# A change to a kernel

A Trainium2 kernel in raw Bass. Each change is traced through the code before it is run; then its result is given, and at the end why.

## The inputs

From the reference program:

~~~python
D_MODEL = 1024
BATCH = 1
SEQ = 512
DEPTH = 1
CTX_LEN = 256
GRID_W = 64
EPS = 1e-6
HEAD_DIM = 64
ROPE_THETA = 10000.0
ATT_HEADS = 8
ATT_KV_HEADS = 2
ATT_GROUP = ATT_HEADS // ATT_KV_HEADS
WINDOW = 128
ATT_BLOCK = 128
ATT_Q_W = ATT_HEADS * HEAD_DIM
ATT_KV_W = ATT_KV_HEADS * HEAD_DIM
SSM_HEADS = 8
SSM_HEAD_DIM = 64
SSM_INNER = SSM_HEADS * SSM_HEAD_DIM
SSM_GROUPS = 2
SSM_STATE = 64
SSM_CONV = 3
SSM_CHUNK = 128
SSM_BC_W = SSM_GROUPS * SSM_STATE
SSM_XBC_W = SSM_INNER + 2 * SSM_BC_W
DT_MIN = 0.001
DT_MAX = 0.1
FNET_GROUPS = 8
FNET_GROUP_DIM = 64
FNET_WIDTH = FNET_GROUPS * FNET_GROUP_DIM
SCONV_WIDTH = 512
SCONV_K = 3
N_BRANCHES = 4
BRANCH_W = 512
IN_SIZES = (ATT_Q_W, ATT_KV_W, ATT_KV_W, SSM_INNER, SSM_XBC_W, 2 * SSM_HEADS, FNET_WIDTH, 3 * SCONV_WIDTH)
IN_PROJ_W = sum(IN_SIZES)
N_EXPERTS = 32
N_EXPERT_GROUPS = 8
EXPERTS_PER_GROUP = N_EXPERTS // N_EXPERT_GROUPS
TOP_K = 2
D_EXPERT = 512
EXPERT_BLOCK = 128
~~~

The reference program's inputs, by name, type and shape:

~~~text
x: float32 [1, 512, 1024]
c: float32 [1, 1024]
ctx: float32 [1, 256, 1024]
c_ctx: float32 [1024]
norm1_w: float32 [1, 1024]
norm2_w: float32 [1, 1024]
w_ada: float32 [1, 1024, 6144]
b_ada: float32 [1, 6144]
w_in: float32 [1, 1024, 4112]
attn_sink: float32 [1, 8]
ssm_conv_w: float32 [1, 3, 768]
ssm_conv_b: float32 [1, 768]
ssm_dt_bias: float32 [1, 2, 8]
ssm_a_log: float32 [1, 2, 8]
ssm_d: float32 [1, 8]
ssm_norm_w: float32 [1, 512]
sconv_w: float32 [1, 3, 512]
w_gate: float32 [1, 1024, 4096]
b_gate: float32 [1, 4096]
w_branch: float32 [1, 4, 512, 1024]
w_o: float32 [1, 1024, 1024]
w_router: float32 [1024, 32]
router_bias: float32 [32]
moe_w1: float32 [1, 32, 1024, 512]
moe_w3: float32 [1, 32, 1024, 512]
moe_w2: float32 [1, 32, 512, 1024]
final_norm_w: float32 [1024]
~~~

## The kernel

This version passes the check below. Parts that the changes do not touch are left out, as marked.

~~~python
from contextlib import ExitStack
import numpy as np
import concourse.bass as bass
from concourse import mybir
F32 = mybir.dt.float32
FR = mybir.dt.float32r
I32 = mybir.dt.int32
U32 = mybir.dt.uint32
ALU = mybir.AluOpType
ACT = mybir.ActivationFunctionType
AX = mybir.AxisListType
P = 128
D, KD = 1024, 8
S, NCH = 512, 4
SC, NCC = 256, 2
EPS = 1e-6
NEG = -1.0e30
HD = 64
NE, NG, EPG = 32, 8, 4
BLK = 128
MAXB = 2 * S // BLK + NE - 1
UNIT = 4096
TILE = 1024
RING, HI_RING = 5, 3
PAIRS = (MAXB + 1) // 2
NTAB = 2 * PAIRS + 2
C_ID, C_LE, C_GE, C_LT, C_GT, C_ONE, C_PERM, C_BD, C_MASK = 0, 128, 256, 384, 512, 640, 768, 896, 1152
C_N = C_MASK + 7 * 128
Q_G1, Q_G2, Q_GF, Q_BADA, Q_BG, Q_CW, Q_CB, Q_SW, Q_SN, Q_C, Q_EPS, Q_EPS4, Q_ZERO, Q_IOTA, Q_DUMP, Q_DST = (
    0, 8, 16, 24, 72, 104, 122, 128, 140, 144, 160, 161, 162, 163, 164, 165)
Q_N = 173
R_DTB, R_ALOG, R_D, R_SINK, R_RB, R_IE, R_IG, R_IB = 0, 16, 32, 40, 48, 80, 112, 120
R_N = 248
MIX_ORDER = (3, 2, 0, 1)
def timeline():
    t = [("mod01",), ("ssq",), ("ssqc",), ("mod", 0), ("v",), ("dt",), ("vc",)]
    macc = 0
    def tile(*jobs):
        nonlocal t, macc
        t += jobs
        if macc and macc % 4 == 0:
            t += [("mod", macc // 4)]
        if macc < 32:
            t += [("macc", macc)]
        macc += 1
    for m in range(6):
        tile(("xbc", m), ("xbcc", m))
    tile(("k",), ("kc",))
    for m in range(4):
        tile(("fu", m), *([("rot", 0)] if m == 0 else []))
    t += [("dec",)]
    for m in range(4):
        tile(("q", m), *([("rot", m)] if m else []))
    for m in range(4):
        tile(("cg", m), *([("rot", 4)] if m == 0 else []))
        tile(("sx", m))
        tile(("bg", m))
    for i in range(4):
        tile(("zk", i))
    t += [("macc", 31), ("mod", 8)] + [("z", c) for c in range(NCH)]
    t += [("xtr", c) for c in (4, 5, 0, 1, 2, 3)] + [("btr", 0), ("btr", 1)]
    t += [("V", 0), ("V", 1), ("F", 0), ("V", 2), ("F", 1), ("V", 3), ("F", 2), ("F", 3)]
    ssm = [("st", d, k) for k in range(5) for d in range(2)]
    for c in range(NCH):
        for g in range(2):
            ssm += [("G", c, g), ("seg", c, g, 0), ("seg", c, g, 1), ("yoff", c, g), ("y", c, g)]
    ssm += [("ynorm",)] + [("ytr", c) for c in range(NCH)]
    n_att = 32 + 3
    point = att_step = 0
    def side():
        nonlocal point, att_step
        out = []
        if (point % 2 == 0 or point % 8 == 7) and att_step < n_att:
            h = att_step
            att_step += 1
            if h < 32:
                out.append(("S", h))
            if 0 <= h - 2 < 32:
                out.append(("T", h - 2))
            if 0 <= h - 3 < 32:
                out.append(("O", h - 3))
        elif ssm:
            out.append(ssm.pop(0))
        point += 1
        return out
    for i, n in enumerate(MIX_ORDER):
        if i == 3:
            t += ssm
            ssm = []
        for d in range(8):
            t += [("gate", n, d)] + side() + side() + [("proj", n, d)] + side() + side()
    t += [("wo", d) for d in range(8)]
    t += [("ssq2",), ("rt",), ("rtt",)] + [("h2tr", c) for c in range(NCH)] + [("cnt",), ("tab",), ("bexp",)]
    return t
def tile_of(s):
    k = s[0]
    if k in ("xbc", "xbcc"):
        return "xbc", s[1]
    if k in ("k", "kc", "v", "vc"):
        return (k[0],)
    if k in ("fu", "q", "cg", "sx", "bg", "zk", "gate", "wo", "macc"):
        return s
    if k == "proj":
        return "branch", s[1], s[2] // 2
    return None
def tile_order():
    order, last = [], {}
    for s in timeline():
        x = tile_of(s)
        if x is not None:
            if x not in last:
                order.append(x)
            last[x] = s
    return order, last
ROT3 = {"xbc", "xbcc", "k", "kc", "dt", "v", "vc", "fu", "q", "rot", "cg", "sx", "bg", "wo"}
def bank_plan(steps):
    used, plan, rot, alt = {}, {}, 0, 0
    for s in steps:
        k = s[0]
        if k in ROT3:
            b = rot % 3
            rot += 1
        elif k == "gate":
            b = s[2] % 2
        elif k == "proj":
            b = 2
        elif k == "S":
            b = 3
        elif k == "h2tr":
            b = 3 + s[1] % 2 * 2
        elif k in ("V", "T"):
            b = 5
        elif k in ("xtr", "btr", "F"):
            b = 3
        elif k == "ssq2" or s == ("mod", 0):
            b = 0
        elif k in ("ssqc", "rtt"):
            b = 1
        elif k == "ssq":
            b = 3
        elif k in ("ynorm", "mod01", "macc", "zk"):
            continue
        elif k == "z":
            b = 3 + s[1]
        elif k == "rt":
            b = 7
        elif k == "cnt":
            b = 2
        elif k == "tab":
            b = 2
        else:
            b = 7
        used[b] = used.get(b, 0) + 1
        plan[s] = (b, used[b])
    return plan
def head(h):
    blk, g, j = h // 8, (h // 4) % 2, h % 4
    if blk == 0:
        return blk, g, j, [0, 1, 4, 5], 3 * P
    keys = [4, 5] + [c for c in (blk - 1, blk, blk + 1) if c < NCH]
    return blk, g, j, keys, 0
def hd_index(h):
    return h // 4 % 2 * 4 + h % 4
def chunk_cols(c):
    return c * P if c < NCH else S + 2 + (c - NCH) * P
class Tally:
    def __init__(self, eng):
        self.eng, self.count, self.last = eng, {}, None
    def __call__(self, sem, value=None):
        n = self.count.get(sem.name, 0) + 1 if value is None else value
        self.count[sem.name] = n
        self.last = (sem, n)
        return sem, 1
    def settle(self):
        if self.last:
            self.eng.wait_ge(*self.last)
            self.last = None
def build(nc, xT, ctxT, adaw, stream, consts, cossin, dft, cols, rows, wdt, wrt, w1, w3, w2, h2d, ybuf, outT):
    ctx = ExitStack()
    BASE = 16512
    def at(name, off, shape, dt=F32):
        return nc.alloc_sbuf_tensor_at(name, shape, dt, offset=BASE + off)
    ring = at("ring", 0, [P, RING, TILE])
    ring_lo = at("ring_lo", 0, [P, RING, TILE], FR)
    ring_hi = at("ring_hi", RING * TILE * 4, [P, HI_RING, TILE], FR)
    Hhi = at("Hhi", 32768, [P, KD, S], FR)
    Hlo = at("Hlo", 177344, [P, KD, S], FR)
    ada = [at(f"ada{i}", o, [P, UNIT]) for i, o in enumerate((32768, 73728, 90112, 177344))]
    Hx = at("Hx", 141504, [P, KD, S])
    hcx = at("hcx", 157888, [P, KD, SC])
    hchi = at("hchi", 118976, [P, KD, SC], FR)
    hclo = at("hclo", 49152, [P, KD, SC], FR)
    mhi = at("mhi", 32768, [P, KD, S], FR)
    mlo = at("mlo", 49152, [P, KD, S], FR)
    dftm = at("dftm", 49152, [P, 2, NCH, S])
# ... lines 196 to 198 left out
    V = at("V", 65536, [P, 2, NCH * 256])
    E = at("E", 65536, [P, 2, S])
# ... lines 201 to 205 left out
    PT = at("PT", 73728 + 7680, [P, 640])
# ... lines 207 to 228 left out
    H = at("H", 177344, [P, KD, S])
    CT = at("CT", 193728, [P, C_N])
    o = 193728 + C_N * 4
    def up(n):
        return (n + 31) // 32 * 32
    QC = at("QC", o, [P, Q_N]); o += up(Q_N * 4)
    RW = at("RW", o, [P, R_N]); o += up(R_N * 4)
    WDT = at("WDT", o, [P, KD, 16]); o += up(512)
    rsx = at("rsx", o, [P, S]); macc = at("macc", o, [P, S]); mtmp = at("mtmp", o, [P, S]); o += up(2048)
    rsc = at("rsc", o, [P, SC]); o += up(1024)
    mods = at("mods", o, [P, 48, 2]); o += up(384)
    A1 = at("A1", o, [P, KD, 2]); o += up(64)
    half = at("half", o, [P, 56]); o += up(224)
    sil = at("sil", o, [P, 16]); o += up(64)
    dtv = at("dtv", o, [P, 6, 16]); o += up(384)
    dta = at("dta", o, [P, 6, 16]); o += up(384)
    ea = at("ea", o, [P, 16]); o += up(64)
# ... lines 246 to 255 left out
    WR = at("WR", m0, [P, KD, NE]); m0 += 1024
# ... lines 257 to 288 left out
    gat = at("gat", 0, [P, 2, NCH, D])
    fin = at("fin", 32768, [P, NCH, D])
    sq3 = at("sq3", 49152, [P, KD, S])
    x2 = at("x2", 98304, [P, KD, S])
    psum = ctx.enter_context(nc.psum_tensor("psum", [P, 8, 512], F32))
    def bk(b, n=1):
        return psum[:, b:b + n, :].rearrange("p b n -> p (b n)")
    steps = timeline()
    plan = bank_plan(steps)
    full = [ctx.enter_context(nc.semaphore(f"bank_full{i}")) for i in range(8)]
    empty = [ctx.enter_context(nc.semaphore(f"bank_read{i}")) for i in range(8)]
    def sem(name):
        return ctx.enter_context(nc.semaphore(name))
    x_in, c_in, const_in, cs_in, dft_in, small_in = map(sem, "x_in c_in const_in cs_in dft_in small_in".split())
    tile_in = [sem(f"tile_in{i}") for i in range(RING)]
    ada_in = [sem(f"ada_in{i}") for i in range(4)]
    hi_ready, lo_ready, hhi_ready, hlo_ready, zk_done, mhi_ready, mlo_ready = map(
        sem, "hi_ready lo_ready hhi_ready hlo_ready zk_done mhi_ready mlo_ready".split())
    wdt_in, macc_ready = sem("wdt_in"), sem("macc_ready")
    x_again, wr_in = sem("x_again"), sem("wr_in")
    dve_c, act_c, pool_c = sem("dve_chain"), sem("act_chain"), sem("pool_chain")
    sq_ready, std_ready, silu_e, sil_ready, prep_ready = map(sem, "sq_ready std_ready silu_e sil_ready prep_ready".split())
    hm_ready, h_ready, padz = map(sem, "hm_ready h_ready padz".split())
    conv_done, tanh_done, xbc_ready, rope_ready = map(sem, "conv_done tanh_done xbc_ready rope_ready".split())
# ... lines 313 to 321 left out
    y_out, gat_in, h2_out, tab_ready = sem("y_out"), [sem(f"gat_in{c}") for c in range(NCH)], sem("h2_out"), sem("tab_ready")
    xr_in = [sem(f"xr_in{j}") for j in range(2)]
    fin_ready, fT_full, x2_ready, sq3_ready, ssq3_full, std3, out_ready, out_done, lg_ready, slot_ready = map(
        sem, "fin_ready fT_full x2_ready sq3_ready ssq3_full std3 out_ready out_done lg_ready slot_ready".split())
    x1_done, sq2_ready, h2_pre, h2_ready, half_ready = map(sem, "x1_done sq2_ready h2_pre h2_ready half_ready".split())
    rexp, rt_ready, asg_ready, bex_ready, route_done, brow_done, h2t_done = map(sem, "rexp rt_ready asg_ready bex_ready route_done brow_done h2t_done".split())
    order, last_use = tile_order()
    raw_index = {x: i for i, x in enumerate(order)}
    whole = {("v",)} | {x for x in order if x[0] in ("macc", "branch")}
    split_tiles = [x for x in order if x not in whole]
    split_index = {x: i for i, x in enumerate(split_tiles)}
    split_at = {}
    for s_ in timeline():
        x_ = tile_of(s_)
        if x_ in split_index and x_ not in [tile_of(q_) for q_ in split_at]:
            if split_index[x_] + 2 < len(split_tiles):
                split_at[s_] = split_index[x_] + 2
    def place(x):
        return ring[:, raw_index[x] % RING, :]
    def hi_place(x):
        return ring_hi[:, split_index[x] % HI_RING, :]
    def lo_place(x):
        return ring_lo[:, raw_index[x] % RING, :]
    def arrived(eng, x):
        i = raw_index[x]
        eng.wait_ge(tile_in[i % RING], 16 * (i // RING + 1))
    def released(eng, x):
        s = last_use[x]
        if s[0] == "macc":
            eng.wait_ge(macc_ready, s[1] + 1)
        elif s[0] == "zk" and s[1] < 3:
            eng.wait_ge(zk_done, s[1] + 1)
        else:
            job_full(eng, ("z", 3) if s[0] == "zk" else s)
    def job_full(eng, s):
        b, n = plan[s]
        eng.wait_ge(full[b], n)
    def job_read(eng, s):
        b, n = plan[s]
        eng.wait_ge(empty[b], n)
    def claim(eng, s):
        b, n = plan[s]
        if n > 1:
            eng.wait_ge(empty[b], n - 1)
        return b
    st_chunk = ([4, 5, 0, 1, 2, 3], [5, 4, 3, 2, 1, 0])
# ... lines 368 to 372 left out
    def _(sp):
        sp.dma_start(QC[:, :], cols).then_inc(small_in, 16)
        sp.dma_start(RW[:, :], rows).then_inc(small_in, 16)
        sp.dma_start(ada[0][:, :], adaw[0]).then_inc(ada_in[0], 16)
        sp.dma_start(ada[1][:, :], adaw[1]).then_inc(ada_in[1], 16)
        sp.dma_start(Hx[:, :, :], xT).then_inc(x_in, 16)
        sp.dma_start(CT[:, :], consts).then_inc(const_in, 16)
        sp.dma_start(ada[2][:, :], adaw[2]).then_inc(ada_in[2], 16)
        sp.dma_start(hcx[:, :, :], ctxT).then_inc(c_in, 16)
        sp.dma_start(ada[3][:, :], adaw[3]).then_inc(ada_in[3], 16)
        sp.dma_start(WDT[:, :, :], wdt).then_inc(wdt_in, 16)
        for i, x in enumerate(order):
            if i >= RING:
                released(sp, order[i - RING])
            sp.dma_start(place(x), stream[i]).then_inc(tile_in[i % RING], 16)
            if x == ("xbc", 0):
                sp.dma_start(cs[:, :, :], cossin).then_inc(cs_in, 16)
            if x == ("fu", 2):
                job_full(sp, ("kc",))
                sp.dma_start(dftm[:, :, :, :], dft).then_inc(dft_in, 16)
        job_full(sp, ("gate", MIX_ORDER[-1], 7))
        sp.dma_start(H[:, :, :], xT).then_inc(x_again, 16)
        job_full(sp, ("proj", MIX_ORDER[-1], 7))
# ... lines 396 to 420 left out
    def _(pe):
        def mm(out, lhsT, rhs, start, stop):
            return nc.tensor.matmul(out, lhsT, rhs, start=start, stop=stop)
        ID = CT[:, C_ID:C_ID + P]
        def three(out, w_hi, w_lo, h_hi, h_lo, start, stop):
            mm(out, w_hi, h_hi, start, False)
            mm(out, w_hi, h_lo, False, False)
            return mm(out, w_lo, h_hi, False, stop)
        def split_there(x):
            pe.wait_ge(hi_ready, split_index[x] + 1)
            pe.wait_ge(lo_ready, split_index[x] + 1)
        def project(s, cols, x, ctx_side):
            b = claim(pe, s)
            hi, lo = hi_place(x), lo_place(x)
            h_hi, h_lo = (hchi, hclo) if ctx_side else (Hhi, Hlo)
            for k in range(KD):
                ins = three(bk(b)[:, 0:cols], hi[:, k * P:k * P + P], lo[:, k * P:k * P + P], h_hi[:, k, :], h_lo[:, k, :],
                            k == 0, k == KD - 1)
            return ins.then_inc(full[b], 1)
        for s in steps:
            k0 = s[0]
            if k0 in ("ssq", "ssqc"):
                if k0 == "ssq":
                    pe.wait_ge(const_in, 16)
                b = claim(pe, s)
                n = S if k0 == "ssq" else SC
                for k in range(KD):
# ... lines 448 to 450 left out
                    else:
                        pe.wait_ge(sq_ready, KD + k // 2 + 1)
                        rhs = sq[:, KD + k // 2, (k % 2) * SC:(k % 2) * SC + SC]
                    ins = mm(bk(b)[:, 0:n], CT[:, C_ONE:C_ONE + P], rhs, k == 0, k == KD - 1)
                ins.then_inc(full[b], 1)
            elif k0 == "mod" and s[1]:
                b = claim(pe, s)
                pe.wait_ge(macc_ready, 4 * s[1])
                for j in range(4):
                    ins = mm(bk(b)[:, 2 * j:2 * j + 2], macc[:, j * P:j * P + P], CT[:, C_ONE:C_ONE + 2], True, True)
                ins.then_inc(full[b], 1)
            elif k0 in ("mod01", "mod"):
                b = plan[("mod", 0)][0]
                units = (0, 1) if k0 == "mod01" else (2, 3)
                if k0 == "mod01":
                    pe.wait_ge(sil_ready, 1)
                for u in units:
                    pe.wait_ge(ada_in[u], 16)
                    for j in range(4):
                        o = (u * 4 + j) * 2
                        for k in range(KD):
                            ins = mm(bk(b)[:, o:o + 2], ada[u][:, k * S + j * P:k * S + j * P + P],
                                     sil[:, 2 * k:2 * k + 2], k == 0, k == KD - 1)
                if k0 == "mod":
                    ins.then_inc(full[b], 1)
            elif k0 in ("xbc", "xbcc", "k", "kc", "fu", "q", "cg", "sx", "bg"):
                ctx_side = k0 in ("xbcc", "kc")
                split_there(tile_of(s))
                if s == ("xbc", 0):
                    pe.wait_ge(hhi_ready, KD)
                    pe.wait_ge(hlo_ready, KD)
                if s == ("xbcc", 0):
                    pe.wait_ge(hhi_ready, KD + NCH)
                    pe.wait_ge(hlo_ready, KD + NCH)
                project(s, SC if ctx_side else S, tile_of(s), ctx_side)
            elif k0 in ("v", "vc"):
                b = claim(pe, s)
                arrived(pe, ("v",))
                pe.wait_ge(h_ready, KD if k0 == "v" else 2 * KD)
                for c in range(NCH if k0 == "v" else NCC):
                    for k in range(KD):
                        src = Hx if k0 == "v" else hcx
                        ins = mm(bk(b)[:, c * P:c * P + P], src[:, k, c * P:c * P + P],
                                 place(("v",))[:, k * P:k * P + P], k == 0, k == KD - 1)
                ins.then_inc(full[b], 1)
            elif k0 == "dt":
                b = claim(pe, s)
                pe.wait_ge(wdt_in, 16)
                pe.wait_ge(h_ready, 2 * KD)
                for c in range(6):
                    src, cc = (Hx, c) if c < NCH else (hcx, c - NCH)
                    for k in range(KD):
                        ins = mm(bk(b)[:, c * 16:c * 16 + 16], src[:, k, cc * P:cc * P + P], WDT[:, k, :],
                                 k == 0, k == KD - 1)
                ins.then_inc(full[b], 1)
            elif k0 == "zk":
                split_there(s)
                hi, lo = hi_place(s), lo_place(s)
                for c in range(NCH):
                    b = claim(pe, ("z", c)) if s[1] == 0 else plan[("z", c)][0]
# ... lines 511 to 518 left out
            elif k0 == "rot":
                b = claim(pe, s)
                job_read(pe, ("k",) if s[1] == 0 else ("q", s[1] - 1))
                mm(bk(b), CT[:, C_PERM:C_PERM + P], ropet[:, s[1] % 2, :], True, True).then_inc(full[b], 1)
            elif k0 == "dec":
                b = claim(pe, s)
# ... lines 525 to 575 left out
            elif k0 == "G":
# ... lines 577 to 579 left out
                mm(bk(b)[:, 0:P], xbcT[g * 64:g * 64 + 64, 4, o:o + P], xbcT[g * 64:g * 64 + 64, 5, o:o + P],
                   True, True).then_inc(full[b], 1)
            elif k0 == "seg":
                c, g, d = s[1:]
                b = claim(pe, s)
                pe.wait_ge(am_ready, 2 * (2 * c + g) + d + 1)
                m = C_GT if d == 0 else C_LT
                mm(bk(b), CT[:, m:m + P], Am[:, d, :], True, True).then_inc(full[b], 1)
            elif k0 == "yoff":
                c, g = s[1:]
# ... lines 590 to 706 left out
            elif k0 == "bexp":
                b = claim(pe, s)
                pe.wait_ge(bex_ready, 1)
                mm(bk(b)[0:1, 0:P], bec[:, 0:1], ID, True, True).then_inc(full[b], 1)
            elif k0 == "tab":
                b = claim(pe, s)
# ... lines 713 to 718 left out
        XB, HB, YB = bk(0, 2), bk(3, 2), bk(5, 2)
        def to_channels(j):
            for d in range(KD):
                ins = nc.tensor.transpose(XB[:, d * BLK:d * BLK + BLK], xr[:, j, d * P:d * P + P], ID)
            return ins
# ... lines 724 to 769 left out
    def _(act):
        t = Tally(act)
        def A(out, in_, f, **kw):
            return nc.scalar.activation(out, in_, f, **kw)
        act.wait_ge(small_in, 32)
        A(sil[:, :], QC[:, Q_C:Q_C + 16], ACT.Exp, scale=-1.0).then_inc(*t(silu_e))
        A(ea[:, :], RW[:, R_ALOG:R_ALOG + 16], ACT.Exp).then_inc(*t(ea_ready))
        act.wait_ge(x_in, 16)
        for k in range(KD):
            A(sq[:, k, :], Hx[:, k, :], ACT.Square).then_inc(*t(sq_ready))
        act.wait_ge(c_in, 16)
        for k in range(NCC * 2):
            A(sq[:, KD + k, :], hcx[:, 2 * k:2 * k + 2, :].rearrange("p a n -> p (a n)"), ACT.Square).then_inc(*t(sq_ready))
        def split_hi(i):
            x = split_tiles[i]
            arrived(act, x)
            if i >= HI_RING:
                released(act, split_tiles[i - HI_RING])
            A(hi_place(x), place(x), ACT.Copy).then_inc(*t(hi_ready))
            t.settle()
        for s in steps:
            k0 = s[0]
            t.settle()
            if s in split_at:
                split_hi(split_at[s])
            if k0 in ("ssq", "ssqc"):
                b, _n = plan[s]
                job_full(act, s)
                n, out = (S, rsx) if k0 == "ssq" else (SC, rsc)
                A(out[:, :], bk(b)[:, 0:n], ACT.Sqrt, scale=1.0 / D, bias=QC[:, Q_EPS:Q_EPS + 1]).then_inc(*t(empty[b], plan[s][1]))
            elif s == ("mod", 0):
                for w, dst in enumerate((Hx, hcx)):
                    for k in range(KD):
                        act.wait_ge(hm_ready, w * KD + k + 1)
                        A(dst[:, k, :], dst[:, k, :], ACT.Identity, bias=mods[:, k, w:w + 1]).then_inc(*t(h_ready))
                act.wait_ge(h_ready, 2 * KD)
                for k in range(KD):
                    A(Hhi[:, k, :], Hx[:, k, :], ACT.Copy).then_inc(*t(hhi_ready))
                split_hi(0)
                for k in range(NCH):
                    A(hchi[:, 2 * k:2 * k + 2, :], hcx[:, 2 * k:2 * k + 2, :], ACT.Copy).then_inc(*t(hhi_ready))
                split_hi(1)
            elif k0 in ("xbc", "xbcc"):
# ... lines 813 to 819 left out
                if k0 == "xbc":
                    A(pads[:, m % 2, 1:1 + S], bk(b), ACT.Copy).then_inc(*t(empty[b], plan[s][1]))
                else:
                    A(pads[:, m % 2, S + 3:S + 3 + SC], bk(b)[:, 0:SC], ACT.Copy).then_inc(*t(empty[b], plan[s][1]))
                    for mm_ in ([m - 1] if m else []) + ([m] if m == 5 else []):
                        act.wait_ge(conv_done, mm_ + 1)
# ... lines 826 to 828 left out
            elif k0 in ("k", "q"):
# ... lines 830 to 832 left out
                if i >= 2:
                    act.wait_ge(rope_ready, i - 1)
                A(ropet[:, i % 2, :], bk(b), ACT.Copy).then_inc(*t(empty[b], plan[s][1]))
            elif k0 in ("kc", "v", "vc", "fu"):
                b, _n = plan[s]
# ... lines 838 to 840 left out
                n = SC if k0 in ("kc", "vc") else S
                A(out, bk(b)[:, 0:n], ACT.Copy).then_inc(*t(empty[b], plan[s][1]))
            elif k0 == "dt":
                act.wait_ge(dt_abs, 1)
# ... lines 845 to 849 left out
            elif k0 == "cg":
# ... lines 851 to 855 left out
                else:
                    job_read(act, ("sx", m - 1))
                A(th[:, 0, 0:S], bk(b), ACT.Copy).then_inc(*t(empty[b], plan[s][1]))
            elif k0 == "z":
                c = s[1]
# ... lines 861 to 867 left out
            elif k0 in ("xtr", "btr"):
                b, _n = plan[s]
                job_full(act, s)
                if k0 == "xtr":
                    A(xs[:, s[1], :], bk(b), ACT.Copy).then_inc(*t(empty[b], plan[s][1]))
                else:
                    A(btm[:, 3 * s[1]:3 * s[1] + 3, :].rearrange("p a n -> p (a n)"), bk(b)[:, 0:384],
                      ACT.Copy).then_inc(*t(empty[b], plan[s][1]))
            elif k0 == "V":
                ft = s[1]
# ... lines 878 to 881 left out
                if ft >= 2:
                    job_full(act, ("F", ft - 2))
                A(V[:, ft % 2, :], bk(b, 2), ACT.Copy).then_inc(*t(empty[b], plan[s][1]))
            elif k0 == "S":
                h = s[1]
                W = len(head(h)[3]) * P
# ... lines 888 to 892 left out
            elif k0 == "T":
                h = s[1]
                b, _n = plan[s]
                W = len(head(h)[3]) * P
# ... lines 897 to 899 left out
                else:
                    job_full(act, ("O", h - 1))
                A(PT[:, 0:W], bk(b, 2)[:, 0:W], ACT.Copy).then_inc(*t(empty[b], plan[s][1]))
            elif k0 == "seg":
                c, g, d = s[1:]
# ... lines 905 to 929 left out
            elif s == ("wo", 0):
                job_full(act, ("gate", MIX_ORDER[-1], 7))
                for k in range(KD):
                    act.wait_ge(merge_done, 3 * KD + k + 1)
                    A(mhi[:, k, :], merged[:, k, :], ACT.Copy).then_inc(*t(mhi_ready))
            elif k0 == "ssq2":
                for k in range(KD):
# ... lines 937 to 947 left out
            elif k0 == "h2tr":
                b, _n = plan[s]
                job_full(act, s)
                A(h2t[:, s[1], :], bk(b, 2), ACT.Copy).then_inc(*t(empty[b], plan[s][1]))
            elif k0 == "rt":
                b, _n = plan[s]
                job_full(act, s)
                A(lgT[:, :], bk(b)[0:NE, :], ACT.Copy).then_inc(*t(empty[b], plan[s][1]))
            elif k0 == "rtt":
                act.wait_ge(lg_ready, 1)
                A(w32[:, :, :], lg[:, :, :], ACT.Exp, scale=-1.0).then_inc(*t(rexp))
        act.sem_inc(ya_done, 1)
        XB, HB, YB = bk(0), bk(3), bk(5)
        act.wait_ge(xb_full, 1)
        A(xb[:, 0, 0:S], XB, ACT.Copy).then_inc(xba_ready, 1)
        act.wait_ge(route_done, 2)
        n = act.value_load(nbk[0:1, 0:1], min_val=1, max_val=MAXB)
        with act.Fori(0, PAIRS) as i:
            for j in range(2):
                b = i * 2 + j
                with act.If(b < n):
                    act.wait_ge(gate_mm, b + 3)
                    A(sg[:, :], HB, ACT.Sigmoid).then_inc(sig_ready, 1)
                    act.wait_ge(xb_full, b + 2)
                    A(xb[:, 1 - j, 0:S], XB, ACT.Copy).then_inc(xba_ready, 1)
                    act.wait_ge(down_mm, b + 3)
                    act.wait_ge(y_left, b + 1)
                    A(ysb[:, j, 0:S], YB, ACT.Copy).then_inc(ya_done, 1)
        for k in range(KD):
            act.wait_ge(x2_ready, k + 1)
# ... lines 978 to 981 left out
    def _(v):
        t = Tally(v)
        V_ = nc.vector
        def link(ins):
            ins.then_inc(*t(dve_c))
            t.settle()
        def TT(out, a, b, op):
            return V_.tensor_tensor(out, a, b, op)
# ... lines 990 to 993 left out
        link(V_.reciprocal(sil[:, :], sil[:, :]))
        TT(sil[:, :], sil[:, :], QC[:, Q_C:Q_C + 16], ALU.mult).then_inc(*t(sil_ready))
        def split_lo(i):
            x = split_tiles[i]
            v.wait_ge(hi_ready, i + 1)
            TT(lo_place(x), place(x), hi_place(x).bitcast(F32), ALU.subtract).then_inc(*t(lo_ready))
            t.settle()
        def conv(x, w, a, n):
            link(V_.scalar_tensor_tensor(a, x[:, 1:1 + n], w[1], a, ALU.mult, ALU.add))
            return V_.scalar_tensor_tensor(a, x[:, 2:2 + n], w[2], a, ALU.mult, ALU.add)
        def xbc_finish(m):
            v.wait_ge(tanh_done, m + 1)
            V_.scalar_tensor_tensor(xbcT[:, m, :], th[:, m % 2, 0:770], 1.0, acc[:, m % 2, 0:770], ALU.add,
                                    ALU.mult).then_inc(*t(xbc_ready))
        def norm_probs(h):
            W = len(head(h)[3]) * P
            v.wait_ge(exp_done, 2 * h + 2)
            link(TT(amx[:, h, 4:5], amx[:, h, 2:3], amx[:, h, 3:4], ALU.add))
            link(V_.reciprocal(amx[:, h, 5:6], amx[:, h, 4:5]))
            V_.tensor_scalar(sc[:, h % 3, 0:W], sc[:, h % 3, 0:W], amx[:, h, 5:6], None, ALU.mult).then_inc(*t(prob_ready))
        def hb(ap, n):
            return ap.unsqueeze(2).to_broadcast([P, ap.shape[1], n])
        for s in steps:
# ... lines 1017 to 1032 left out
            elif s == ("mod", 0):
# ... lines 1034 to 1047 left out
                for k in range(KD):
                    v.wait_ge(hhi_ready, k + 1)
                    TT(Hlo[:, k, :], Hx[:, k, :], Hhi[:, k, :].bitcast(F32), ALU.subtract).then_inc(*t(hlo_ready))
                split_lo(0)
                for k in range(NCH):
                    v.wait_ge(hhi_ready, KD + k + 1)
                    TT(hclo[:, 2 * k:2 * k + 2, :], hcx[:, 2 * k:2 * k + 2, :], hchi[:, 2 * k:2 * k + 2, :].bitcast(F32),
                       ALU.subtract).then_inc(*t(hlo_ready))
                split_lo(1)
            elif k0 == "macc":
                j = s[1]
                if j and j % 4 == 0:
                    job_full(v, ("mod", j // 4))
                arrived(v, s)
                for kk in range(2):
                    k = 2 * (j % 4) + kk
                    w, sc_ = place(s)[:, kk * S:kk * S + S], sil[:, 2 * k:2 * k + 1]
                    if k == 0:
                        link(V_.tensor_scalar(macc[:, :], w, sc_, None, ALU.mult))
                    elif kk == 0:
                        link(V_.scalar_tensor_tensor(macc[:, :], w, sc_, macc[:, :], ALU.mult, ALU.add))
                    else:
                        V_.scalar_tensor_tensor(macc[:, :], w, sc_, macc[:, :], ALU.mult, ALU.add).then_inc(*t(macc_ready))
            elif k0 == "mod":
                job_full(v, s)
                o = 16 + 4 * (s[1] - 1)
                TT(mods[:, o:o + 4, :], bk(b)[:, 0:8].rearrange("p (j w) -> p j w", w=2),
                   hb(QC[:, Q_BADA + o:Q_BADA + o + 4], 2), ALU.add).then_inc(*t(empty[b], plan[s][1]))
            elif k0 == "xbcc":
                m = s[1]
                job_read(v, ("xbc", m))
# ... lines 1079 to 1087 left out
            elif k0 == "dt":
                job_full(v, s)
                T_ = [dts[:, i, :] for i in range(8)]
# ... lines 1091 to 1149 left out
            elif k0 == "S":
                h = s[1]
                keys, mo = head(h)[3:]
                W = len(keys) * P
# ... lines 1154 to 1156 left out
                V_.scalar_tensor_tensor(sc[:, h % 3, 0:W], bk(b, 2)[:, 0:W], HD ** -0.5,
                                        CT[:, C_MASK + mo:C_MASK + mo + W], ALU.mult, ALU.add).then_inc(*t(empty[b], plan[s][1]))
                job_read(v, s)
                link(V_.tensor_reduce(amx[:, h, 0:1], sc[:, h % 3, 0:W], AX.X, ALU.max))
# ... lines 1161 to 1189 left out
            elif k0 == "G":
# ... lines 1191 to 1193 left out
                else:
                    TT(Gm[:, 0, :], bk(b)[:, 0:P], CT[:, C_LE:C_LE + P], ALU.mult).then_inc(*t(gm_ready))
                TT(Gm[:, 1, :], bk(b)[:, 0:P], CT[:, C_GE:C_GE + P], ALU.mult).then_inc(*t(empty[b], plan[s][1]))
            elif k0 == "seg":
                c, g, d = s[1:]
# ... lines 1199 to 1232 left out
            elif k0 == "proj":
# ... lines 1234 to 1241 left out
                else:
                    job_read(v, s)
                    TT(merged[:, d, :], merged[:, d, :], mtmp[:, :], ALU.add).then_inc(*t(merge_done))
            elif k0 == "wo":
                d = s[1]
# ... lines 1247 to 1273 left out
                def first_max(out, x, iota, tmp, sm):
                    n = x.shape[2]
                    link(V_.tensor_reduce(sm, x, AX.X, ALU.max))
                    link(TT(tmp, x, sm.unsqueeze(2).to_broadcast([P, NCH, n]), ALU.is_equal))
                    link(V_.scalar_tensor_tensor(tmp, tmp, -1000.0, iota.unsqueeze(1).to_broadcast([P, NCH, n]),
                                                 ALU.mult, ALU.add))
                    link(V_.tensor_reduce(sm, tmp, AX.X, ALU.min))
                    link(TT(out, tmp, sm.unsqueeze(2).to_broadcast([P, NCH, n]), ALU.is_equal))
# ... lines 1282 to 1285 left out
                def flat(x):
                    return x.rearrange("p c g -> p (c g)").unsqueeze(2).to_broadcast([P, NCH * 8, 4])
# ... lines 1288 to 1300 left out
            elif k0 == "cnt":
                job_full(v, s)
                C = cnt
# ... lines 1304 to 1311 left out
                link(V_.tensor_reduce(bec[:, 1:2], bex[:, :], AX.X, ALU.add))
                V_.tensor_scalar(bec[:, 0:1], bec[:, 1:2], float(NE - 1), None, ALU.min).then_inc(*t(bex_ready))
                rk = bk(b)[:, NE:NE + NCH * NE].rearrange("p (c n) -> p c n", n=NE)
                st64 = C[:, 3, :].unsqueeze(1).to_broadcast([P, NCH, NE])
# ... lines 1316 to 1341 left out
        XB, HB, YB = bk(1), bk(3, 2), bk(6)
# ... lines 1343 to 1377 left out
    def _(g_):
        t = Tally(g_)
        G_ = nc.gpsimd
        def hb(ap, n):
            return ap.unsqueeze(2).to_broadcast([P, ap.shape[1], n])
# ... lines 1383 to 1422 left out
        for j in range(2):
            G_.tensor_copy(idx[:, j:j + 1], tabt[:, j:j + 1]).then_inc(idx_ready, 1)
            g_.wait_ge(idx_ready, j + 1)
            G_.indirect_dma_start(out=xr[:, j, :], out_offset=None, in_=h2d,
                                  in_offset=bass.IndirectOffsetOnAxis(ap=idx[:, j:j + 1], axis=0),
                                  bounds_check=S - 1, oob_is_err=False).then_inc(xr_in[j], 16)
        g_.wait_ge(route_done, 2)
        n = g_.value_load(nbk[0:1, 0:1], min_val=1, max_val=MAXB)
        with g_.Fori(0, PAIRS) as i:
            for j in range(2):
                b = i * 2 + j
                with g_.If(b < n):
# ... lines 1435 to 1439 left out
                    G_.indirect_dma_start(out=xr[:, j, :], out_offset=None, in_=h2d,
                                          in_offset=bass.IndirectOffsetOnAxis(ap=idx[:, j:j + 1], axis=0),
                                          bounds_check=S - 1, oob_is_err=False).then_inc(xr_in[j], 16)
                    G_.tensor_copy(idx[:, 2 + j:3 + j], tabd[:, bass.ds(b, 1)]).then_inc(idx_ready, 1)
                    g_.wait_ge(idx_ready, 2 * b + 4)
# ... lines 1445 to 1447 left out
                    G_.indirect_dma_start(out=ybuf, in_=ysb[:, j, :], in_offset=None,
                                          out_offset=bass.IndirectOffsetOnAxis(ap=idx[:, 2 + j:3 + j], axis=0),
                                          bounds_check=2 * S - 1, oob_is_err=False).then_inc(y_out, 16)
                    g_.wait_ge(y_out, b * 16 + 16)
                    g_.sem_inc(y_left, 1)
# ... lines 1453 to 1462 left out
    same = p // HD == f // HD
# ... lines 1464 to 1482 left out
def kernel(**inputs):
# ... lines 1484 to 1488 left out
    def chan(x, n):
        return x.reshape(n, P, -1).transpose(1, 0, 2)
# ... lines 1491 to 1493 left out
    cut = _np.cumsum([0, 512, 128, 128, 512, 768, 16, 512, 1536])
    q, k, v, z, xbc, dt, fu, su = [w_in[:, cut[i]:cut[i + 1]] for i in range(8)]
    q = q.reshape(D, 2, 4, HD).transpose(0, 2, 1, 3).reshape(D, 512)
    in_tiles = {"xbc": xbc, "k": k, "v": v, "fu": fu, "q": q, "z": z}
    wo, wg = a["w_o"][0], a["w_gate"][0]
    def units(w):
        n = w.shape[1] // S
        return w.reshape(KD, P, n, S).transpose(2, 1, 0, 3).reshape(n, P, UNIT)
    ada = units(a["w_ada"][0])
    def tile(x):
        kind = x[0]
        if kind == "macc":
            return ada[4 + x[1] // 4][:, x[1] % 4 * TILE:x[1] % 4 * TILE + TILE]
        if kind == "branch":
            b = a["w_branch"][0][x[1]]
            if x[1] == 0:
                b = b.reshape(2, 4, HD, D).transpose(1, 0, 2, 3).reshape(512, D)
            return chan(b[:, x[2] * 256:x[2] * 256 + 256], 4).reshape(P, TILE)
        if kind == "zk":
            return chan(z[x[1] * 256:x[1] * 256 + 256], 2).reshape(P, TILE)
        if kind == "gate":
            w, m = wg, x[1] * KD + x[2]
        elif kind == "wo":
            w, m = wo, x[1]
        elif kind in ("bg", "cg", "sx"):
            w, m = su, ("bg", "cg", "sx").index(kind) * 4 + x[1]
        else:
            w, m = in_tiles[kind], x[1] if len(x) > 1 else 0
        return chan(w[:, m * P:m * P + P], KD).reshape(P, TILE)
    stream = _np.stack([tile(x) for x in tile_order()[0]])
    def col(x):
        return x.reshape(-1, P).T
# ... lines 1526 to 1531 left out
        _np.zeros((P, 1), _np.float32), _np.arange(P, dtype=_np.float32)[:, None],
        2 * S + _np.arange(P, dtype=_np.float32)[:, None],
        _np.arange(P, dtype=_np.float32)[:, None] + P * _np.arange(8, dtype=_np.float32) - 2 * S], axis=1)
# ... lines 1535 to 1541 left out
    ins = {"xT": xT, "ctxT": ctxT, "adaw": ada[:4], "stream": stream, "consts": consts, "cossin": cossin, "dft": dft, "cols": cols,
           "rows": rows, "wdt": chan(dt, KD), "wrt": chan(a["w_router"], KD), "w1": w1, "w3": w3, "w2": w2}
    ins = {"in_" + k: _np.ascontiguousarray(v) for k, v in ins.items()}
    nc = _bacc.Bacc("TRN2", target_bir_lowering=False, num_devices=1)
    aps = {k[3:]: nc.dram_tensor(k, list(v.shape), _mybir.dt.from_np(v.dtype), kind="ExternalInput").ap()
           for k, v in ins.items()}
    aps["ybuf"] = nc.dram_tensor("expert_rows", [2 * S, D], _mybir.dt.float32, kind="Internal").ap()
    aps["h2d"] = nc.dram_tensor("token_rows", [S, D], _mybir.dt.float32, kind="Internal").ap()
    aps["outT"] = nc.dram_tensor("outT", [P, KD, S], _mybir.dt.float32, kind="ExternalOutput").ap()
# ... lines 1551 to 1555 left out
~~~

## The check

Each version is built for the chip and then run in the instruction-level simulator with its race detector on. The run must end, and the outputs must be finite and agree with the reference within bounds. A version can fail by a data race, a semaphore race, a deadlock, NaN or inf, wrong values, a read of memory that it has not written, or a refusal by the build. The simulator fills memory that was never written with NaN and refuses most reads of bytes that still belong to an earlier tile. The race detector takes semaphore waits and drains, with what follows from them, as order. Queue order serves between TensorE's matmuls and transposes, except in the row-tile case below; on another engine it does not order a compute instruction's write after an earlier compute instruction's read, whatever the distance. It also counts as data races, when nothing orders them, two engines on one PSUM bank and 32-partition quadrant, reads included; two matmuls from different row tiles of one tiling mode into one bank and quadrant; and two Pool instructions in which different Q7 cores both read or both write the same 16 partitions, the cores being counted from each operand's start partition. A wait on an engine's compute instruction covers its earlier compute instructions. Most reads of SBUF or PSUM bytes last written under another tensor's name are refused, padding included.

## Change 1, to the kernel above

~~~diff
--- before.py
+++ after.py
@@ -33,15 +33,14 @@
 R_N = 248
 MIX_ORDER = (3, 2, 0, 1)
 def timeline():
-    t = [("mod01",), ("ssq",), ("ssqc",), ("mod", 0), ("v",), ("dt",), ("vc",)]
+    t = [("mr", 0), ("mr", 1), ("ssq",), ("mr", 2), ("ssqc",), ("mr", 3), ("mod", 0)]
+    t += [("v",), ("dtr", 0), ("dtr", 1), ("vc",), ("dt",)]
     macc = 0
     def tile(*jobs):
         nonlocal t, macc
-        t += jobs
-        if macc and macc % 4 == 0:
+        t += [*jobs, ("macc", macc)]
+        if macc > 4 and macc % 4 == 1:
             t += [("mod", macc // 4)]
-        if macc < 32:
-            t += [("macc", macc)]
         macc += 1
     for m in range(6):
         tile(("xbc", m), ("xbcc", m))
@@ -57,8 +56,8 @@
         tile(("bg", m))
     for i in range(4):
         tile(("zk", i))
-    t += [("macc", 31), ("mod", 8)] + [("z", c) for c in range(NCH)]
-    t += [("xtr", c) for c in (4, 5, 0, 1, 2, 3)] + [("btr", 0), ("btr", 1)]
+    t += [("macc", 31)] + [("z", c) for c in range(NCH)]
+    t += [("xtr", c) for c in (4, 5, 0, 1, 2, 3)] + [("btr", 0), ("btr", 1), ("mod", 8)]
     t += [("V", 0), ("V", 1), ("F", 0), ("V", 2), ("F", 1), ("V", 3), ("F", 2), ("F", 3)]
     ssm = [("st", d, k) for k in range(5) for d in range(2)]
     for c in range(NCH):
@@ -103,16 +102,27 @@
     if k == "proj":
         return "branch", s[1], s[2] // 2
     return None
+def is_split(x):
+    return x[0] not in ("v", "macc", "branch")
 def tile_order():
-    order, last = [], {}
-    for s in timeline():
+    steps, order, first, last = timeline(), [], {}, {}
+    for i, s in enumerate(steps):
         x = tile_of(s)
         if x is not None:
             if x not in last:
                 order.append(x)
+                first[x] = i
             last[x] = s
-    return order, last
-ROT3 = {"xbc", "xbcc", "k", "kc", "dt", "v", "vc", "fu", "q", "rot", "cg", "sx", "bg", "wo"}
+    cut = [x for x in order if is_split(x)]
+    need = dict(first)
+    for i, x in enumerate(cut):
+        need[x] = first[cut[i - 2]] - 0.5 if i > 1 else 0
+    soonest = len(steps)
+    for x in reversed(order):
+        if x[0] != "macc":
+            soonest = need[x] = min(need[x], soonest)
+    return sorted(order, key=lambda x: need[x]), last
+ROT3 = {"xbc", "xbcc", "k", "kc", "dt", "v", "vc", "fu", "q", "rot", "cg", "sx", "bg", "wo", "dtr"}
 def bank_plan(steps):
     used, plan, rot, alt = {}, {}, 0, 0
     for s in steps:
@@ -138,8 +148,14 @@
             b = 1
         elif k == "ssq":
             b = 3
-        elif k in ("ynorm", "mod01", "macc", "zk"):
+        elif k in ("ynorm", "macc", "zk"):
             continue
+        elif k == "mr":
+            b = 4 + s[1]
+        elif k == "O":
+            b = 8
+        elif k in ("st", "G", "y"):
+            b = 9
         elif k == "z":
             b = 3 + s[1]
         elif k == "rt":
@@ -186,6 +202,9 @@
     Hhi = at("Hhi", 32768, [P, KD, S], FR)
     Hlo = at("Hlo", 177344, [P, KD, S], FR)
     ada = [at(f"ada{i}", o, [P, UNIT]) for i, o in enumerate((32768, 73728, 90112, 177344))]
+    modrow = at("modrow", 110784, [2, 4, S])
+    dtrow = at("dtrow", 131072, [16, S + SC])
+    ada_ring = at("ada_ring", 149696, [P, 2, TILE])
     Hx = at("Hx", 141504, [P, KD, S])
     hcx = at("hcx", 157888, [P, KD, SC])
     hchi = at("hchi", 118976, [P, KD, SC], FR)
@@ -234,7 +253,7 @@
     QC = at("QC", o, [P, Q_N]); o += up(Q_N * 4)
     RW = at("RW", o, [P, R_N]); o += up(R_N * 4)
     WDT = at("WDT", o, [P, KD, 16]); o += up(512)
-    rsx = at("rsx", o, [P, S]); macc = at("macc", o, [P, S]); mtmp = at("mtmp", o, [P, S]); o += up(2048)
+    rsx = at("rsx", o, [P, S]); macc = [at("macc0", o, [P, S]), at("macc1", 170176, [P, S])]; mtmp = at("mtmp", o, [P, S]); o += up(2048)
     rsc = at("rsc", o, [P, SC]); o += up(1024)
     mods = at("mods", o, [P, 48, 2]); o += up(384)
     A1 = at("A1", o, [P, KD, 2]); o += up(64)
@@ -292,15 +311,18 @@
     x2 = at("x2", 98304, [P, KD, S])
     psum = ctx.enter_context(nc.psum_tensor("psum", [P, 8, 512], F32))
     def bk(b, n=1):
+        if b >= 8:
+            return psum[:, 6, 3 * P:4 * P] if b == 8 else psum[:, 4, P:4 * P]
         return psum[:, b:b + n, :].rearrange("p b n -> p (b n)")
     steps = timeline()
     plan = bank_plan(steps)
-    full = [ctx.enter_context(nc.semaphore(f"bank_full{i}")) for i in range(8)]
-    empty = [ctx.enter_context(nc.semaphore(f"bank_read{i}")) for i in range(8)]
+    full = [ctx.enter_context(nc.semaphore(f"bank_full{i}")) for i in range(10)]
+    empty = [ctx.enter_context(nc.semaphore(f"bank_read{i}")) for i in range(10)]
     def sem(name):
         return ctx.enter_context(nc.semaphore(name))
     x_in, c_in, const_in, cs_in, dft_in, small_in = map(sem, "x_in c_in const_in cs_in dft_in small_in".split())
     tile_in = [sem(f"tile_in{i}") for i in range(RING)]
+    ada_tile = [sem(f"ada_tile{i}") for i in range(2)]
     ada_in = [sem(f"ada_in{i}") for i in range(4)]
     hi_ready, lo_ready, hhi_ready, hlo_ready, zk_done, mhi_ready, mlo_ready = map(
         sem, "hi_ready lo_ready hhi_ready hlo_ready zk_done mhi_ready mlo_ready".split())
@@ -326,9 +348,11 @@
     x1_done, sq2_ready, h2_pre, h2_ready, half_ready = map(sem, "x1_done sq2_ready h2_pre h2_ready half_ready".split())
     rexp, rt_ready, asg_ready, bex_ready, route_done, brow_done, h2t_done = map(sem, "rexp rt_ready asg_ready bex_ready route_done brow_done h2t_done".split())
     order, last_use = tile_order()
-    raw_index = {x: i for i, x in enumerate(order)}
-    whole = {("v",)} | {x for x in order if x[0] in ("macc", "branch")}
-    split_tiles = [x for x in order if x not in whole]
+    raw_index = {}
+    for x in order:
+        same = sum((y[0] == "macc") == (x[0] == "macc") for y in raw_index)
+        raw_index[x] = same
+    split_tiles = [x for x in order if is_split(x)]
     split_index = {x: i for i, x in enumerate(split_tiles)}
     split_at = {}
     for s_ in timeline():
@@ -337,14 +361,15 @@
             if split_index[x_] + 2 < len(split_tiles):
                 split_at[s_] = split_index[x_] + 2
     def place(x):
-        return ring[:, raw_index[x] % RING, :]
+        return ada_ring[:, raw_index[x] % 2, :] if x[0] == "macc" else ring[:, raw_index[x] % RING, :]
     def hi_place(x):
         return ring_hi[:, split_index[x] % HI_RING, :]
     def lo_place(x):
         return ring_lo[:, raw_index[x] % RING, :]
     def arrived(eng, x):
+        n = 2 if x[0] == "macc" else RING
         i = raw_index[x]
-        eng.wait_ge(tile_in[i % RING], 16 * (i // RING + 1))
+        eng.wait_ge((ada_tile if x[0] == "macc" else tile_in)[i % n], 16 * (i // n + 1))
     def released(eng, x):
         s = last_use[x]
         if s[0] == "macc":
@@ -381,10 +406,18 @@
         sp.dma_start(hcx[:, :, :], ctxT).then_inc(c_in, 16)
         sp.dma_start(ada[3][:, :], adaw[3]).then_inc(ada_in[3], 16)
         sp.dma_start(WDT[:, :, :], wdt).then_inc(wdt_in, 16)
+        rings = {True: [], False: []}
         for i, x in enumerate(order):
-            if i >= RING:
-                released(sp, order[i - RING])
-            sp.dma_start(place(x), stream[i]).then_inc(tile_in[i % RING], 16)
+            ada_side = x[0] == "macc"
+            before, n = rings[ada_side], 2 if ada_side else RING
+            if len(before) >= n:
+                released(sp, before[-n])
+            elif ada_side:
+                sp.wait_ge(hlo_ready, KD)
+                job_full(sp, ("dtr", 0))
+            before.append(x)
+            j = raw_index[x] % n
+            sp.dma_start(place(x), stream[i]).then_inc((ada_tile if ada_side else tile_in)[j], 16)
             if x == ("xbc", 0):
                 sp.dma_start(cs[:, :, :], cossin).then_inc(cs_in, 16)
             if x == ("fu", 2):
@@ -426,6 +459,14 @@
             mm(out, w_hi, h_hi, start, False)
             mm(out, w_hi, h_lo, False, False)
             return mm(out, w_lo, h_hi, False, stop)
+        def to_columns(u):
+            job_read(pe, ("mr", u))
+            if u == 0:
+                pe.wait_ge(const_in, 16)
+            for j in range(4):
+                o = (4 * u + j) * 2
+                ins = mm(bk(0)[:, o:o + 2], modrow[:, u, j * P:j * P + P], CT[0:2, C_ID:C_ID + 2], True, True)
+            return ins
         def split_there(x):
             pe.wait_ge(hi_ready, split_index[x] + 1)
             pe.wait_ge(lo_ready, split_index[x] + 1)
@@ -457,22 +498,32 @@
                 b = claim(pe, s)
                 pe.wait_ge(macc_ready, 4 * s[1])
                 for j in range(4):
-                    ins = mm(bk(b)[:, 2 * j:2 * j + 2], macc[:, j * P:j * P + P], CT[:, C_ONE:C_ONE + 2], True, True)
-                ins.then_inc(full[b], 1)
-            elif k0 in ("mod01", "mod"):
-                b = plan[("mod", 0)][0]
-                units = (0, 1) if k0 == "mod01" else (2, 3)
-                if k0 == "mod01":
+                    ins = mm(bk(b)[:, 2 * j:2 * j + 2], macc[s[1] % 2][:, j * P:j * P + P], CT[:, C_ONE:C_ONE + 2], True, True)
+                ins.then_inc(full[b], 1)
+            elif k0 == "mr":
+                b = claim(pe, s)
+                u = s[1]
+                if u == 0:
                     pe.wait_ge(sil_ready, 1)
-                for u in units:
-                    pe.wait_ge(ada_in[u], 16)
-                    for j in range(4):
-                        o = (u * 4 + j) * 2
-                        for k in range(KD):
-                            ins = mm(bk(b)[:, o:o + 2], ada[u][:, k * S + j * P:k * S + j * P + P],
-                                     sil[:, 2 * k:2 * k + 2], k == 0, k == KD - 1)
-                if k0 == "mod":
-                    ins.then_inc(full[b], 1)
+                if u == 3:
+                    for q in range(3):
+                        to_columns(q)
+                pe.wait_ge(ada_in[u], 16)
+                for k in range(KD):
+                    ins = mm(bk(b)[0:2, :], sil[:, 2 * k:2 * k + 2], ada[u][:, k * S:k * S + S], k == 0, k == KD - 1)
+                ins.then_inc(full[b], 1)
+            elif k0 == "mod":
+                to_columns(3).then_inc(full[0], 1)
+            elif k0 == "dtr":
+                b = claim(pe, s)
+                src, n = (Hx, S) if s[1] == 0 else (hcx, SC)
+                if s[1] == 0:
+                    pe.wait_ge(wdt_in, 16)
+                else:
+                    pe.wait_ge(h_ready, 2 * KD)
+                for k in range(KD):
+                    ins = mm(bk(b)[0:16, 0:n], WDT[:, k, :], src[:, k, :], k == 0, k == KD - 1)
+                ins.then_inc(full[b], 1)
             elif k0 in ("xbc", "xbcc", "k", "kc", "fu", "q", "cg", "sx", "bg"):
                 ctx_side = k0 in ("xbcc", "kc")
                 split_there(tile_of(s))
@@ -495,13 +546,10 @@
                 ins.then_inc(full[b], 1)
             elif k0 == "dt":
                 b = claim(pe, s)
-                pe.wait_ge(wdt_in, 16)
-                pe.wait_ge(h_ready, 2 * KD)
+                job_read(pe, ("dtr", 0))
+                job_read(pe, ("dtr", 1))
                 for c in range(6):
-                    src, cc = (Hx, c) if c < NCH else (hcx, c - NCH)
-                    for k in range(KD):
-                        ins = mm(bk(b)[:, c * 16:c * 16 + 16], src[:, k, cc * P:cc * P + P], WDT[:, k, :],
-                                 k == 0, k == KD - 1)
+                    ins = mm(bk(b)[:, c * 16:c * 16 + 16], dtrow[:, c * P:c * P + P], CT[0:16, C_ID:C_ID + 16], True, True)
                 ins.then_inc(full[b], 1)
             elif k0 == "zk":
                 split_there(s)
@@ -797,6 +845,15 @@
                 job_full(act, s)
                 n, out = (S, rsx) if k0 == "ssq" else (SC, rsc)
                 A(out[:, :], bk(b)[:, 0:n], ACT.Sqrt, scale=1.0 / D, bias=QC[:, Q_EPS:Q_EPS + 1]).then_inc(*t(empty[b], plan[s][1]))
+            elif k0 == "mr":
+                b, _n = plan[s]
+                job_full(act, s)
+                A(modrow[:, s[1], :], bk(b)[0:2, :], ACT.Copy).then_inc(*t(empty[b], plan[s][1]))
+            elif k0 == "dtr":
+                b, _n = plan[s]
+                job_full(act, s)
+                o, n = (0, S) if s[1] == 0 else (S, SC)
+                A(dtrow[:, o:o + n], bk(b)[0:16, 0:n], ACT.Copy).then_inc(*t(empty[b], plan[s][1]))
             elif s == ("mod", 0):
                 for w, dst in enumerate((Hx, hcx)):
                     for k in range(KD):
@@ -1056,18 +1113,19 @@
                 split_lo(1)
             elif k0 == "macc":
                 j = s[1]
-                if j and j % 4 == 0:
-                    job_full(v, ("mod", j // 4))
+                if j >= 8 and j % 4 == 0:
+                    job_full(v, ("mod", j // 4 - 1))
+                acc_ = macc[(j // 4 + 1) % 2][:, :]
                 arrived(v, s)
                 for kk in range(2):
                     k = 2 * (j % 4) + kk
                     w, sc_ = place(s)[:, kk * S:kk * S + S], sil[:, 2 * k:2 * k + 1]
                     if k == 0:
-                        link(V_.tensor_scalar(macc[:, :], w, sc_, None, ALU.mult))
+                        link(V_.tensor_scalar(acc_, w, sc_, None, ALU.mult))
                     elif kk == 0:
-                        link(V_.scalar_tensor_tensor(macc[:, :], w, sc_, macc[:, :], ALU.mult, ALU.add))
+                        link(V_.scalar_tensor_tensor(acc_, w, sc_, acc_, ALU.mult, ALU.add))
                     else:
-                        V_.scalar_tensor_tensor(macc[:, :], w, sc_, macc[:, :], ALU.mult, ALU.add).then_inc(*t(macc_ready))
+                        V_.scalar_tensor_tensor(acc_, w, sc_, acc_, ALU.mult, ALU.add).then_inc(*t(macc_ready))
             elif k0 == "mod":
                 job_full(v, s)
                 o = 16 + 4 * (s[1] - 1)
~~~

### Trace

1. Hunks in order.
- `timeline`: four `mr` jobs replace `mod01`; `dtr` 0, 1 precede `dt`; `macc` follows every tile; `mod` u comes after `macc` 4u+1; `mod 8` moves behind `btr`.
- `tile_order`: the stream is sorted by `need`; `dtr` joins `ROT3`.
- `bank_plan`: `mr` u takes bank 4+u; `O` takes pseudo-bank 8; `st`, `G`, `y` take pseudo-bank 9.
- New tensors: `modrow` (110784, [2,4,512]), `dtrow` (131072, [16,768]), `ada_ring` (149696, 8192 B), `macc1` (170176).
- `bk`: 8 is bank 6, columns 384..511; 9 is bank 4, columns 128..511; `full` and `empty` grow to 10; `ada_tile` added.
- `raw_index`, `place`, `arrived` and the SP loop: two rings.
- PE: `to_columns`, `mr`, `dtr`, new `dt`. ACT: copies for `mr`, `dtr`. DVE: two `macc` buffers.

2. Are `mr` and `to_columns` ordered? PE writes `bk(4+u)[0:2, :]` after `sil_ready` and `ada_in[u]`; ACT copies after `job_full` and increments `empty[4+u]`; `to_columns(u)` opens with `job_read`. `modrow` spans 110784..118976, ending where `hchi` starts. Bank 0 gets single matmuls with start and stop, columns 0..31; only the written-bits clear, the data stays. `full[0]` reaches 1 from `to_columns(3)`, matching plan (0,1). `ada[0]` lies under `Hhi` and `ada[3]` under `Hlo`; both are written after `("mod", 0)`, behind all `mr` matmuls in TensorE order. Whether `sq` overlaps `modrow` or `dtrow` depends on lines left out.

3. Is `ada_ring` loaded over live data? `Hx` spans 141504..157888; `ada_ring` covers 149696..157888, which is `Hx[:, 4:8, :]`. Readers: ACT `Hhi` copies, DVE `Hlo` subtractions, PE `v`, PE `dtr 0`. The first two loads wait `hlo_ready >= KD` (each subtraction waits on `hhi_ready`) and `job_full(sp, ("dtr", 0))`, which follows `v` on PE. The new `dt` reads only `dtrow`. All printed readers are covered. `macc1` spans 170176..172224, beyond `hcx` (ends 166080); other tenants there are in omitted lines.

4. `dtr 0` reads `Hx` with only `wdt_in`: the earlier `v` job waits `h_ready >= KD` on the same queue. `dtr 1` waits `2 * KD`. `dt` reads `dtrow` columns 0..767 in six chunks, both copies awaited by `job_read`. Rotation: `v` bank 0, `dtr 0` bank 1, `dtr 1` bank 2, `vc` bank 0, `dt` bank 1; each `claim` awaits one reader's increment. Chunk order 0..3 sequence, 4..5 context is kept.

5. Double `macc`. Tiles number 6+1+4+4+12+4 = 31, so `macc` 0..30 plus the explicit 31. `mod` u is placed at macc 5, 9, ..., 29, giving u = 1..7; `mod 8` comes late. Group j = 0..3 writes `macc[1]`, read by `mod 1` as `macc[1 % 2]`; j = 4..7 writes `macc[0]`, read by `mod 2`; j = 28..31 writes `macc[(7+1) % 2] = macc[0]`, read by `mod 8`. At j = 8 DVE awaits `mod 1`, at j = 28 `mod 6`: the last reader of that buffer each time. `macc[0]` shares bytes with `rsx` (dead after the prologue) and `mtmp` (`proj`, after DVE has awaited `mod 8`). Do late `mod` values reach earlier users? `mod 8` still precedes `V` and all gates; uses between are omitted.

6. Can the SP queue deadlock? `need`: xbc 0, 1 get 0, `v` is pulled to 0 by the reversed minimum; the stable sort gives v, xbc0, xbc1, then xbc2 (first[xbc0] − 0.5), macc0, xbc3, macc1, xbc4. The sixth main tile, xbc4, waits for release of `v` (job `vc`); earlier in the queue macc0 waits `dtr 0` and `hlo_ready`, neither needing later loads. macc2 waits `macc_ready >= 1`. Each split tile is needed two split jobs early, with ring depth 5; a branch tile adds one more live slot; within five. The branch clamp keeps order. `cs` still follows xbc0; `dftm` follows `("fu", 2)` with `job_full(kc)`: fu2 is needed at fu0, after `kc`; fu0 and fu1 load before. No cycle appears.

7. Do pseudo-banks 8 and 9 collide with real jobs? The check counts two engines on one bank and quadrant as a race whatever the columns; the Trainium skill, PSUM — Partial Sum Buffer, says a different address in the same bank and quadrant still collides. Before, `O`, `st`, `G`, `y` fell to `b = 7` and were serialised by `claim`.
`S` has plan bank 3 and DVE reads `bk(b, 2)[:, 0:W]`. For head 0, keys [0,1,4,5], W = 512: bank 3 only. For blk 1 and 2, five keys, W = 640: columns 0..127 of bank 4. For blk 3, keys [4,5,2,3], W = 512. So heads 8..23 use bank 4, and `T` (bank 5, `bk(b, 2)[:, 0:W]`) uses bank 6, columns 0..127. The new regions avoid those columns but not those banks.

8. Run `side()`. Attention steps fall at points with residue 0, 2, 4, 6, 7 mod 8: five of eight; SSM pops at 1, 3, 5. h = 8 is the fourth step of the second octet, point 14. h = 10 is point 16 and emits `S 10`, `T 8`, `O 7` consecutively. On PE: `T 8` writes banks 5 and 6 and increments `full[5]`; ACT then runs `A(PT[:, 0:W], bk(b, 2)[:, 0:W], ACT.Copy)` on all 128 partitions, reading bank 6. PE proceeds to `O 7`, writing inside `psum[:, 6, 384:512]`. Its claim is on `empty[8]`. It needs the copy of `T 7` into `PT`, not that of `T 8`. Could `O 7` wait for the `T 8` copy? ACT runs `job_full(act, ("O", h - 1))` before that copy, so the copy of `T 8` comes after `O 7` completes: that pair is ordered. But the reader of `O 7` in bank 6 (omitted lines) is also released by `full[8]`. If it is DVE, it runs alongside the ACT copy of `T 8` from bank 6; if ACT, it is serial. Either way the next `T 9` write to bank 6 claims only `empty[5]`, the `T 8` copy, which precedes the `O 7` read in step order, so nothing printed orders that read against the PE write.

9. Bank 4. `S 8` at point 14 writes bank 4; the SSM pop at point 13 is the sixth `st` job (pops at 1, 3, 5, 9, 11, 13). PE writes it inside `psum[:, 4, 128:512]`, a non-PE engine reads it after `full[9]`. PE passes `proj` and reaches `S 8`, whose claim is `empty[3]` for `S 7`, issued at point 12, before that `st`. `proj` claims the previous `proj`, also earlier. So the `S 8` matmuls into bank 4 are not ordered after the `st` read. Likewise `S 10` (point 16) is read by DVE while the `st` write at point 17 depends, in the printed lines, on `empty[9]` alone. The extra waits inside `S` and `st` are partly left out, but the diff changes none of them, and before it these jobs shared no bank.

10. Also `V` uses `bk(5, 2)`, `z` banks 3..6: the first `st` and `O` have n = 1 and claim nothing, though many intervening waits probably cover them.

11. Weighing. The modulation, `dt`, ring and `macc` rework closes on printed waits. The sharing of banks 4 and 6 by column ranges, with separate semaphores, leaves a PE write unordered against another engine's read in the same bank and quadrant from head 8 onward. It does not depend on schedule. Overlaps in omitted allocations could strike earlier, but none is shown. The forecast is a PSUM bank conflict reported as a data race.

Verdict before the run: it fails with a data race (chance of passing: 7 in 100).

### Result

The version failed with a data race.

~~~text
PsumBankConflict: PSUM bank conflict (core 0): DVE READ(psum) and the earlier PE WRITE(psum) both use PSUM bank 4, partitions 0-31, and nothing orders them: the earlier instruction is PE instruction #1396 and engine DVE is only synchronized with PE instructions through #1387.
Prior Instruction I-2212 :  PE Matmult out=[dt.float32@psum_set+2048:[[4096, 128], [1, 128]]] in=[dt.float32@kT_92_set+256:[[512, 64], [1, 128]], dt.float32@qT_89_set+128:[[2048, 64], [1, 128]]] start_tensor_calc=True stop_tensor_calc=True tile_size=(64, 128) tile_position=(0, 0)  update:S[bank_full3]++1
Current Instruction I-6368 : DVE TensorTensor wait:S[dve_chain]>=109 out=[dt.float32@prevS_84_set+1536:[[2048, 128], [1, 256]]] in=[dt.float32@ytmp_81_set:[[768, 128], [1, 256]], dt.float32@psum_set+2176:[[4096, 128], [1, 256]]] op=AluOpType.add  update:S[bank_read9]++1
~~~

## Trying a fix

Steps 7 and 9 find it. `psum_set+2048` is bank 4, column 0, written by an `S` matmul (#1396, `bank_full3`); DVE reads `psum_set+2176`, pseudo-bank 9, synchronized only through #1387. Bank 6 repeats the slip. Gate, `proj`, `S` and `T` occupy banks 0..6, leaving bank 7.

~~~diff
--- before.py
+++ after.py
@@ -153,8 +153,4 @@
         elif k == "mr":
             b = 4 + s[1]
-        elif k == "O":
-            b = 8
-        elif k in ("st", "G", "y"):
-            b = 9
         elif k == "z":
             b = 3 + s[1]
@@ -312,11 +308,9 @@
     psum = ctx.enter_context(nc.psum_tensor("psum", [P, 8, 512], F32))
     def bk(b, n=1):
-        if b >= 8:
-            return psum[:, 6, 3 * P:4 * P] if b == 8 else psum[:, 4, P:4 * P]
         return psum[:, b:b + n, :].rearrange("p b n -> p (b n)")
     steps = timeline()
     plan = bank_plan(steps)
-    full = [ctx.enter_context(nc.semaphore(f"bank_full{i}")) for i in range(10)]
-    empty = [ctx.enter_context(nc.semaphore(f"bank_read{i}")) for i in range(10)]
+    full = [ctx.enter_context(nc.semaphore(f"bank_full{i}")) for i in range(8)]
+    empty = [ctx.enter_context(nc.semaphore(f"bank_read{i}")) for i in range(8)]
     def sem(name):
         return ctx.enter_context(nc.semaphore(name))
~~~

`O`, `st`, `G` and `y` fall to `b = 7`, so one `full`/`empty` pair and `claim` serialise them with the other bank 7 jobs. `mr` 3 adds one use there, which `bank_plan` counts. The order of jobs is the same on every engine, so no cyclic wait is expected. The remaining risk is a later fault hidden so far, likely in left-out tenants of the reused SBUF bytes; the earlier stages already ran without a report. Passing is likely. Chance of passing: 84 in 100.

The patched version passed the check.

The patched version passes, which bears out the cause for bank 4; it was not run on a chip. The patch cures the fault: the moved jobs leave the banks of `S` and `T`. It gives up the two column-range slots, so `O`, `st`, `G` and `y` again share one claim chain, while the other reworks stay. No run tested the bank 6 part alone. That bank 6 "repeats the slip" is therefore not shown: the reader of `O` and some waits of `T` and `O` are left out. That bytes are reused by left-out tenants was a guess.

## Why change 1 failed

The rule, from the message and from the Trainium skill, PSUM — Partial Sum Buffer: two engines on one bank and quadrant must be ordered even at disjoint columns. That page measures error 1004 and wrong reads when such accesses overlap, so a chip is exposed too. Before the change these jobs took `b = 7`, a bank that neither `S` nor `T` reaches, and shared its `full` and `empty` counts.

The trace in hindsight. Step 9 decided it, after step 7 found W = 640 and the rule. Points 13 and 14 and the six pops recount correctly.

Step 4 is false in "each `claim` awaits one reader's increment": `dtr 1` is the first job on bank 2, n = 1, and waits for nothing.

Steps 8, 9 and 10 rested on left-out lines. The message settles that no unseen wait orders the `S` write and the `st` read. The reported pair fits the one that step 9 names first: DVE reads an `st` result while it is synchronized with TensorE only through #1387, and the `S` write is the later #1396. In the run the write came before the read. The patched version keeps `modrow`, `dtrow`, `macc1` and the late `mod` jobs, which closes the doubts of steps 2, 3 and 5 for the check. The possible bank 6 fault of step 8 and the doubt of step 10 were not run by themselves.

To carry over. When a change carves a column range of a PSUM bank into a new job slot with its own semaphores, list every job that touches that physical bank, including those that spill in through `bk(b, 2)`. Check that each pair on different engines is ordered by a wait; disjoint columns in one quadrant do not protect them.
